# A change to a kernel

A Trainium2 kernel in raw Bass. Each change is traced through the code before it is run; then its result is given, and at the end why.

## The inputs

From the reference program:

~~~python
D_MODEL = 1024
BATCH = 1
SEQ = 256
DEPTH = 2
CHUNK = 64
Q_BLOCK = 128
EPS = 1e-6
N_MOD = 6
MLA_HEADS = 8
MLA_NOPE = 64
MLA_ROPE = 32
MLA_V = 64
Q_LORA = 256
KV_LORA = 128
ROPE_BASE = 10000.0
SB_HEADS = 8
SB_HEAD_DIM = 64
MLA_WIDTH = MLA_HEADS * MLA_V
SB_WIDTH = SB_HEADS * SB_HEAD_DIM
MIX_WIDTH = MLA_WIDTH + SB_WIDTH
IN_COLS = Q_LORA + KV_LORA + MLA_ROPE + 3 * SB_WIDTH
SPLIT_POINTS = (Q_LORA, Q_LORA + KV_LORA, Q_LORA + KV_LORA + MLA_ROPE,
                Q_LORA + KV_LORA + MLA_ROPE + SB_WIDTH,
                Q_LORA + KV_LORA + MLA_ROPE + 2 * SB_WIDTH)
D_FF = 2560
N_EXPERTS = 8
TOP_K = 2
D_FF_EXPERT = 3584
N_DENSE = (DEPTH + 1) // 2
N_MOE = DEPTH // 2
kernel_name = 'hymba_mla_stickbreaking_moe_adaln_chunk_causal'
_drawn_inputs = setup_inputs
def setup_inputs(seed: int = 0) -> dict:
    key = jax.random.key(seed)
    ks = jax.random.split(key, 24)
    f32 = jnp.float32
    def nrm(k, shape, scale):
        return jax.random.normal(k, shape, f32) * scale
    def gain(k, shape):
        return 1.0 + 0.1 * jax.random.normal(k, shape, f32)
    offset = jax.random.randint(ks[2], (BATCH, 1), 0, 64) * CHUNK
    positions = (offset + jnp.arange(SEQ, dtype=jnp.int32)[None, :]).astype(jnp.int32)
    return {
        'x': nrm(ks[0], (BATCH, SEQ, D_MODEL), 1.0),
        'c': nrm(ks[1], (BATCH, D_MODEL), 1.0),
        'positions': positions,
        'w_ada': nrm(ks[3], (DEPTH, D_MODEL, N_MOD * D_MODEL), 0.5 * D_MODEL ** -0.5),
        'b_ada': nrm(ks[4], (DEPTH, N_MOD * D_MODEL), 0.02),
        'g_mix': gain(ks[5], (DEPTH, D_MODEL)),
        'g_ffn': gain(ks[6], (DEPTH, D_MODEL)),
        'w_in': nrm(ks[7], (DEPTH, D_MODEL, IN_COLS), D_MODEL ** -0.5),
        'g_q_lat': gain(ks[8], (DEPTH, Q_LORA)),
        'w_uq': nrm(ks[9], (DEPTH, Q_LORA, MLA_HEADS * (MLA_NOPE + MLA_ROPE)), Q_LORA ** -0.5),
        'g_kv_lat': gain(ks[10], (DEPTH, KV_LORA)),
        'w_ukv': nrm(ks[11], (DEPTH, KV_LORA, MLA_HEADS * (MLA_NOPE + MLA_V)), KV_LORA ** -0.5),
        'g_grp_mla': gain(ks[12], (DEPTH, MLA_WIDTH)),
        'g_grp_sb': gain(ks[13], (DEPTH, SB_WIDTH)),
        'w_out': nrm(ks[14], (DEPTH, MIX_WIDTH, D_MODEL), MIX_WIDTH ** -0.5),
        'w_ff_gate': nrm(ks[15], (N_DENSE, D_MODEL, D_FF), D_MODEL ** -0.5),
        'w_ff_up': nrm(ks[16], (N_DENSE, D_MODEL, D_FF), D_MODEL ** -0.5),
        'w_ff_down': nrm(ks[17], (N_DENSE, D_FF, D_MODEL), D_FF ** -0.5),
        'w_router': nrm(ks[18], (N_MOE, D_MODEL, N_EXPERTS), D_MODEL ** -0.5),
        'b_router': nrm(ks[19], (N_MOE, N_EXPERTS), 0.01),
        'w_ex_gate': nrm(ks[20], (N_MOE, N_EXPERTS, D_MODEL, D_FF_EXPERT), D_MODEL ** -0.5),
        'w_ex_up': nrm(ks[21], (N_MOE, N_EXPERTS, D_MODEL, D_FF_EXPERT), D_MODEL ** -0.5),
        'w_ex_down': nrm(ks[22], (N_MOE, N_EXPERTS, D_FF_EXPERT, D_MODEL), D_FF_EXPERT ** -0.5),
        'g_final': gain(ks[23], (D_MODEL,)),
    }
def setup_inputs(seed=0):
    import zlib
    import numpy as np
    out = dict(_drawn_inputs(seed))
    spreads = {}
    factors = {'g_q_lat': 3.918, 'b_router': 7.861}
    for name, (base, spread) in spreads.items():
        noise = np.random.default_rng([zlib.crc32(name.encode()), seed]).standard_normal(out[name].shape)
        drawn = base * np.exp(spread * noise) if base else spread * noise
        out[name] = __import__('jax').numpy.asarray(drawn.astype(out[name].dtype))
    for name, factor in factors.items():
        out[name] = (out[name] * factor).astype(out[name].dtype)
    return out
~~~

## The kernel

This version passes the check below. Parts that the changes do not touch are left out, as marked.

~~~python
import math
from contextlib import ExitStack
from itertools import islice
import numpy as np
import concourse.bass as bass
from concourse import mybir
ALU = mybir.AluOpType
ACT = mybir.ActivationFunctionType
AX = mybir.AxisListType
F32 = mybir.dt.float32
F32R = mybir.dt.float32r
I32 = mybir.dt.int32
U32 = mybir.dt.uint32
P = 128
EPS = 1e-6
# ... lines 16 to 28 left out
def trunk_kernel(nc, x_in, c_in, positions, w_ada, b_ada, g_mix, g_ffn, w_in, g_q_lat, w_uq, g_kv_lat,
                 w_ukv, g_grp_mla, g_grp_sb, w_out, w_ff_gate, w_ff_up, w_ff_down, w_router, b_router,
                 w_ex_gate, w_ex_up, w_ex_down, g_final, out):
    L, D, _ = w_ada.shape
    T = x_in.shape[1]
# ... lines 34 to 41 left out
    RH = RO // 2
    LAT = QL + KVL + RO
    FF = w_ff_gate.shape[2]
    E, FE = w_ex_gate.shape[1], w_ex_gate.shape[3]
    FC, EC = FF // 512, FE // 512
# ... lines 47 to 58 stand in the diff
        end(name, "split")
    def add_ff(kind, c, half):
        if kind == "down":
            r0 = c * 512 + half * 256
            stream.append((w_ff_down[0][r0:r0 + 256, :].rearrange("(k p) n -> p k n", p=P), 2, 1024, "split"))
        else:
            w = w_ff_gate if kind == "gate" else w_ff_up
            stream.append((k_rows(w[0], half, c * 512, 512), 4, 512, "split"))
        if half == 1:
            end((kind, c), "split")
    def ffn_order(chunks):
        o = []
        for c in range(chunks):
# ... lines 72 to 74 left out
        return o + [("down", chunks - 1, 0), ("down", chunks - 1, 1)]
    order = ffn_order(EC)
    ff_order = ffn_order(FC)
    chunks = [(0, c) for c in (0, 2, 1, 3, *range(4, 12))] + [(1, c) for c in (0, 1, 2, 3, 6, 7, 8, 9, 4, 5, 10, 11)]
    IN_FF = range(10, 20)
    ada_units = [(l, c, half) for l, c in chunks for half in range(2)]
# ... lines 81 to 83 left out
    for l in range(L):
        ada = iter(ada_units[8:2 * IN_FF.start] if l == 0 else ada_units[2 * IN_FF.stop:])
# ... lines 86 to 88 left out
        def add_half(w, c0, n, half):
            stream.append((k_rows(w, half, c0, n), 4, n, "split"))
        if l == 0:
# ... lines 92 to 102 left out
            end(("lat", l), "split")
            add_half(w_in[l], LAT + 2 * SW, SW, 1)
            end(("v", l), "split")
# ... lines 106 to 114 left out
        end(("q", l), "split")
        stream.append((w_uq[l].rearrange("(k p) n -> p k n", p=P), 2, H * QW, "pe"))
        end(("uq", l), "pe")
        if l == 1:
            add_half(w_in[l], LAT + SW, SW, 0)
            add_next_ada(1)
            stream.append((w_ukv[l].rearrange("(k p) n -> p k n", p=P), 1, 2 * MW, "pe"))
            end(("ukv", l), "pe")
            add_half(w_in[l], LAT + SW, SW, 1)
            end(("k", l), "split")
        else:
            add_half(w_in[l], LAT + SW, SW, 1)
            end(("k", l), "split")
            stream.append((w_ukv[l].rearrange("(k p) n -> p k n", p=P), 1, 2 * MW, "pe"))
            end(("ukv", l), "pe")
            add_next_ada(3)
        for c in range(2):
# ... lines 132 to 137 left out
            end(("out", l, c), "split")
        add_next_ada(2)
        if l == 0:
            n_ff = len(stream)
            done = 2 * IN_FF.start
            for j, u in enumerate(ff_order):
                add_ff(*u)
                for _ in range(ff_ada.get(j, 0)):
                    add_ada(*ada_units[done])
                    done += 1
            assert done == 2 * IN_FF.stop
# ... lines 149 to 158 stand in the diff
    at = {u: j for j, u in enumerate(order)}
    def sb_heads(i):
        return [i, i + 2, i + 4, i + 6] if i < 2 else [4 * ((i - 2) // 2) + (i - 2) % 2 + a for a in (0, 2)]
    assert NU % RAW == 0 and NU % SPLIT == 0
    PAIRS = E // 2
# ... lines 164 to 172 left out
    pair_at = {u: j for j, u in enumerate(pair_order)}
# ... lines 174 to 180 left out
    with ExitStack() as ctx:
        def sb(name, shape, dt=F32, where=None):
            return (where or ctx).enter_context(nc.sbuf_tensor(name, shape, dt))
        def sem(name):
            return ctx.enter_context(nc.semaphore(name))
        bank = [ctx.enter_context(nc.psum_tensor(f"bank{i}", [P, 512], F32)) for i in range(8)]
# ... lines 187 to 192 stand in the diff
        y = sb("y", [P, G, D])
        mixed = ExitStack()
        sel_s = sb("sel_s", [P, G, P], where=mixed)
        sel_ts = sb("sel_ts", [P, T], F32R, where=mixed)
        now_s = sb("now_s", [P, 4], where=mixed)
        w_slot = sb("w_slot", [P, 2], where=mixed)
        mixed.close()
        gate_m = sb("gate_m", [P, D])
        gate_f = sb("gate_f", [P, D])
        early = ExitStack()
        q_t = sb("q_t", [QW, H, T], where=early)
        k_t = sb("k_t", [QW, H, T], where=early)
        early.close()
        late = ExitStack()
        more_hi = sb("more_hi", [P, UNIT], F32R, where=late)
        more_lo = sb("more_lo", [P, UNIT], F32R, where=late)
        late.close()
# ... lines 210 to 214 left out
        before = sb("before", [P, P])
# ... lines 216 to 220 left out
        cols2 = sb("cols2", [P, 32])
# ... lines 222 to 227 left out
        summed = ExitStack()
        g_pre = sb("g_pre", [P, 512], where=summed)
        u_pre = sb("u_pre", [P, 512], where=summed)
        summed.close()
        ring_sum = sb("ring_sum", [P, 2, 512])
# ... lines 233 to 235 left out
        over = ExitStack()
# ... lines 237 to 250 left out
        here = ExitStack()
        q_tok = sb("q_tok", [P, G, H, QW], where=here)
        k_tok = sb("k_tok", [P, G, H, QW], where=here)
        here.close()
        sub = ExitStack()
        zm = sb("zm", [P, 3, 512], where=sub)
        keep = sb("keep", [P, 4, 512], where=sub)
        sub.close()
        hf = sb("hf", [P, KD, T], where=over)
        over.close()
        ffn = ExitStack()
# ... lines 262 to 264 left out
        norm_only = ExitStack()
        hfn = sb("hfn", [P, KD, T], where=norm_only)
        norm_only.close()
        ff_sum = sb("ff_sum", [P, len(IN_FF), 512], where=ffn)
        ffn.close()
        moe = ExitStack()
        routed = ExitStack()
        ys_hi = sb("ys_hi", [P, D], F32R, where=routed)
        ys_lo = sb("ys_lo", [P, D], F32R, where=routed)
        routed.close()
# ... lines 275 to 303 left out
        moe.close()
        pre = ExitStack()
# ... lines 306 to 314 left out
        pre.close()
        unit_in = [sem(f"unit_in{i}") for i in range(RAW)]
        small_in = sem("small_in"); pos_in = sem("pos_in"); x_in_s = sem("x_in_s")
        bias_in = sem("bias_in"); router_in = sem("router_in"); final_in = sem("final_in")
        hi_done = sem("hi_done"); lo_done = sem("lo_done")
        split_used = sem("split_used"); plain_used = sem("plain_used")
# ... lines 321 to 327 stand in the diff
        z_ready = sem("z_ready"); zm_done = sem("zm_done"); ln_done = sem("ln_done"); keep_done = sem("keep_done")
        cs_ready = sem("cs_ready"); w_done = sem("w_done"); stick_done = sem("stick_done"); pv_done = sem("pv_done")
        osb_done = sem("osb_done")
        latn_done = sem("latn_done"); lat_tp = sem("lat_tp"); latt_done = sem("latt_done")
        kv_act = sem("kv_act"); qtok_done = sem("qtok_done"); vmla_done = sem("vmla_done"); qkrot_done = sem("qkrot_done")
        qk_tp = sem("qk_tp"); qt_act = sem("qt_act"); qt_dve = sem("qt_dve")
        s_ready = sem("s_ready"); max_done = sem("max_done"); p_done = sem("p_done"); p_tp = sem("p_tp")
# ... lines 335 to 360 left out
        def unit_view(n):
            _, k, cols, _ = stream[n]
            return raw[:, n % RAW, 0:k * cols].rearrange("p (k n) -> p k n", k=k)
        pair_hi = [w_hi[:, i, :] for i in range(SPLIT)] + [more_hi[:, :], fifth_hi[:, :]]
        pair_lo = [w_lo[:, i, :] for i in range(SPLIT)] + [more_lo[:, :], fifth_lo[:, :]]
        def unit_wait(eng, n):
# ... lines 367 to 376 stand in the diff
            sp.dma_start(rows2[0:8, :], c_in.rearrange("b (r p) -> (b r) p", p=P)).then_inc(small_in, 16)
            sp.dma_start(rows2[8:12, :], g_q_lat.rearrange("l (r p) -> (l r) p", p=P)).then_inc(small_in, 16)
            sp.dma_start(rows2[12:14, :], g_kv_lat).then_inc(small_in, 16)
            sp.dma_start(rows2[14:22, :], g_grp_mla.rearrange("l (r p) -> (l r) p", p=P)).then_inc(small_in, 16)
            sp.dma_start(rows2[22:30, :], g_grp_sb.rearrange("l (r p) -> (l r) p", p=P)).then_inc(small_in, 16)
            sp.dma_start(rows1[0:nb, :], r1).then_inc(small_in, 16)
            sp.dma_start(rows1[nb:nb + 16, :], g_mix.rearrange("l (r p) -> (l r) p", p=P)).then_inc(small_in, 16)
            sp.dma_start(rows1[nb + 16:nb + 32, :], g_ffn.rearrange("l (r p) -> (l r) p", p=P)).then_inc(small_in, 16)
            with nc.allow_non_contiguous_dma(reason="256 positions, one to a partition"):
                sp.dma_start(pos_i[:, :], positions[0].rearrange("(g p) -> p g", p=P)).then_inc(pos_in, 16)
            for n in range(2):
                load(n)
            sp.dma_start(x[:, :, :], x_in[0].rearrange("(g p) d -> p g d", p=P)).then_inc(x_in_s, 16)
            bias = lambda l, part: b_ada[l:l + 1, part * D:(part + 1) * D].to_broadcast([P, D])
            for n in range(2, N0):
                if n == 17:
                    for part, t in ((2, gate_m), (5, gate_f)):
                        sp.dma_start(t[:, :], bias(0, part)).then_inc(bias_in, 16)
                if n == n_ff + 8:
                    sp.wait_ge(x_done, 4)
                    sp.dma_start(gate_m[:, :], bias(1, 2)).then_inc(bias_in, 16)
                if n == n_second + RAW + 1:
                    sp.wait_ge(x_done, 8)
                    sp.dma_start(gate_f[:, :], bias(1, 5)).then_inc(bias_in, 16)
                load(n)
            def load_expert_unit(n, kind, c, half, e):
                slot = n % RAW
                if kind == "down":
                    r0 = c * 512 + half * 256
                    src = w_ex_down[0, bass.ds(e, 1), r0:r0 + 256, :].rearrange("o (p k) n -> p (o k) n", p=P)
                    dst = raw[:, slot, :].rearrange("p (k n) -> p k n", k=2)
                else:
                    w = w_ex_gate if kind == "gate" else w_ex_up
                    src = w[0, bass.ds(e, 1), half * 512:(half + 1) * 512, c * 512:(c + 1) * 512].rearrange(
                        "o (k p) n -> p (o k) n", p=P)
                    dst = raw[:, slot, :].rearrange("p (k n) -> p k n", k=4)
                sp.dma_start(dst, src).then_inc(unit_in[slot], 16)
            def load_pair(done, of_l, of_s, first=False):
                at_s = []
                for j, (who, kind, c, half) in enumerate(pair_order):
                    if who == "S" and not at_s:
# ... lines 418 to 424 stand in the diff
            sp.dma_start(final_gain[:, :], g_final.rearrange("(o d) -> o d", o=1).to_broadcast([P, D])).then_inc(final_in, 16)
            sp.dma_start(wr[:, :, :], w_router[0].rearrange("(k p) e -> p k e", p=P)).then_inc(router_in, 16)
            sp.dma_start(br[:, :], b_router[0:1, :].to_broadcast([P, E])).then_inc(router_in, 16)
            def expert_at(q, least):
                sp.wait_ge(order_ready, 1)
                return sp.value_load(order_i[0:1, bass.ds(q, 1)], min_val=least, max_val=E - 1)
            load_pair(0, 0, lambda: expert_at(1, 1), first=True)
            with sp.Fori(1, PAIRS) as p:
                load_pair(p * PU, expert_at(p * 2, 1), lambda: expert_at(p * 2 + 1, 1))
            sp.wait_ge(place_done, 1)
            more = sp.value_load(full_i[0:1, 0:1])
            with sp.If(more > P):
                with sp.Fori(0, E) as q:
                    e = expert_at(q, 0)
                    for j, (kind, c, half) in enumerate(order):
                        sp.wait_ge(lo_done, q * NU + (S0 + E * NU + j - RAW + 1))
                        load_expert_unit(N0 + j, kind, c, half, e)
            for g in range(G):
                sp.wait_ge(fin_y, g + 1)
                sp.dma_start(out[0, g * P:(g + 1) * P, :], y[:, g, :]).then_inc(out_done, 16)
            sp.wait_ge(out_done, 16 * G)
        @block.gpsimd
        def _(pool):
# ... lines 448 to 470 left out
            def then(ins):
                ins.then_inc(pool_turn, 1)
# ... lines 473 to 479 left out
            then(pool.tensor_scalar(turns[:, 1, :, :], turns[:, 0, :, :], 0.25, None, ALU.add))
            then(pool.tensor_scalar(turns[:, :, :, :], turns[:, :, :, :], ROUND, None, ALU.add))
            then(pool.tensor_scalar(turns[:, :, :, :], turns[:, :, :, :], -ROUND, None, ALU.add))
            for i in range(2):
                for j, part in enumerate(TURN):
                    src = ang[:, :, :] if j == 0 else rest[:, i, :, :]
                    then(pool.tensor_scalar(trig[:, 0, :, :], turns[:, i, :, :], -part, None, ALU.mult))
                    then(pool.tensor_tensor(rest[:, i, :, :], trig[:, 0, :, :], src, ALU.add))
            then(pool.tensor_scalar(rest[:, 1, :, :], rest[:, 1, :, :], float(np.pi / 2), None, ALU.add))
# ... lines 489 to 492 left out
                pool.tensor_copy(cos2[:, :, 0, half], trig[:, 1, :, :]).then_inc(trig2, 1)
                pool.tensor_scalar(sin2[:, :, 0, half], trig[:, 0, :, :], -1.0 if i == 0 else 1.0, None, ALU.mult).then_inc(trig2, 1)
            pool.memset(fold[:, :], 0.0).then_inc(pool_own, 1)
            for i in range(2):
# ... lines 497 to 502 stand in the diff
            def link(ins):
                ins.then_inc(act_own, 1)
                own[0] += 1
                act_e.wait_ge(act_own, own[0])
            def hi(s):
                n = units_of["split"][s]
                words = stream[n][1] * stream[n][2]
                unit_wait(act_e, n)
# ... lines 511 to 517 left out
            def evacuate(m, dst, gain, shift):
                for k in range(KD):
                    if k % 2 == 0:
                        act_e.wait_ge(h_tp, 4 * m + k // 2 + 1)
                    src = bank[k // 2][:, (k % 2) * T:(k % 2 + 1) * T]
                    if shift is None:
                        act_e.activation(dst[:, k, :], src, ACT.Copy, scale=gain(k)).then_inc(hf_done, 1)
                    else:
                        act_e.activation(dst[:, k, :], src, ACT.Identity, bias=shift(k), scale=gain(k)).then_inc(hf_done, 1)
# ... lines 527 to 536 left out
            for l in range(L):
# ... lines 538 to 551 left out
                if l == 0:
# ... lines 553 to 568 left out
                    act_e.wait_ge(mod_done, 2)
# ... lines 570 to 575 left out
                else:
                    act_e.wait_ge(mod_done, 4 * l + 2)
# ... lines 578 to 603 left out
                for b in range(3):
                    col = 8 + 2 * l + b if b < 2 else 12 + l
                    src = bank[0][:, b * T:(b + 1) * T] if b < 2 else bank[1][:, 0:T]
                    act_e.activation(lat_t[:, b, :], src, ACT.Copy, scale=cols2[:, col:col + 1]).then_inc(latt_done, 1)
                out_of_psum(0)
                out_of_psum(1)
                act_e.wait_ge(plain_used, ends["uq", l])
# ... lines 611 to 620 left out
                act_e.wait_ge(plain_used, ends["ukv", l])
# ... lines 622 to 637 left out
                for i in range(6 + 2):
                    if i < 6:
# ... lines 640 to 647 left out
                        act_e.wait_ge(max_done, t + 1)
# ... lines 649 to 669 left out
                evacuate(m + 1, hf, lambda k: cols2[:, (14 + 4 * l + k if k < 4 else 22 + 4 * l + k - 4):][:, 0:1], None)
# ... lines 671 to 680 left out
                act_e.wait_ge(mod_done, 4 * l + 4)
                evacuate(m + 2, hfn if l == 0 else hfm, gcol(1), scol(1))
                if l == 0:
                    for j, (kind, c, half) in enumerate(ff_order):
# ... lines 685 to 717 left out
            def keep_selection(i, n, ready, dst, done):
                act_e.wait_ge(ready, n + 1)
                act_e.activation(dst[:, :], bank[0][:, 0:T], ACT.Copy).then_inc(done, 1)
                act_e.activation(w_slot[:, i:i + 1], bank[0][:, T:T + 1], ACT.Copy).then_inc(done, 1)
            def pair(p):
# ... lines 723 to 741 left out
                for j, u in enumerate(pair_order):
# ... lines 743 to 788 left out
            def rest_of_expert(q):
# ... lines 790 to 795 left out
                for j, u in enumerate(order):
# ... lines 797 to 831 left out
        def _(dve):
            own = [0]
            def link(ins):
                ins.then_inc(dve_own, 1)
                own[0] += 1
                dve.wait_ge(dve_own, own[0])
            def lo(s):
                n = units_of["split"][s]
                words = stream[n][1] * stream[n][2]
                dve.wait_ge(hi_done, s + 1)
                dve.tensor_tensor(w_lo[:, s % SPLIT, 0:words], raw[:, n % RAW, 0:words],
                                  w_hi[:, s % SPLIT, 0:words].bitcast(F32), ALU.subtract).then_inc(lo_done, 1)
            nsq = [0]
            def variance(cols):
                nsq[0] += cols[-1][1]
                dve.wait_ge(sq_done, nsq[0])
                for i, (a, b, w) in enumerate(cols):
                    ins = dve.tensor_scalar(squares[:, a:b], squares[:, a:b], 1.0 / w, EPS, ALU.mult, ALU.add)
                    if i + 1 < len(cols):
                        link(ins)
                ins.then_inc(var_done, 1)
            def split_operand(m, src, parts=range(4)):
                for j in parts:
                    dve.wait_ge(hf_done, 8 * m + 2 * j + 2)
                    part = slice(2 * j, 2 * j + 2)
                    dve.tensor_copy(h_hi[:, part, :], src[:, part, :]).then_inc(h_done, 1)
                    dve.wait_ge(h_done, 8 * m + 2 * j + 1)
                    dve.tensor_tensor(h_lo[:, part, :], src[:, part, :], h_hi[:, part, :].bitcast(F32),
# ... lines 860 to 864 left out
            def first_mod(half, done):
# ... lines 866 to 868 left out
                dve.tensor_tensor(mod[:, 0, 0, 0, ks], at[:, c0:c0 + 4], cols1[:, c0:c0 + 4], ALU.add).then_inc(done, 1)
                link(dve.tensor_tensor(modt[:, 0, ks], at[:, c1:c1 + 4], cols1[:, c1:c1 + 4], ALU.add))
                dve.scalar_tensor_tensor(out=mod[:, 0, 0, 1, ks], in0=modt[:, 0, ks], scalar=1.0,
                                         in1=cols1[:, 96 + 4 * half:96 + 4 * half + 4], op0=ALU.add, op1=ALU.mult).then_inc(done, 1)
            def mod_shift(l, i, b, c0):
                p0 = l * 48 + 24 * i
                dve.tensor_tensor(mod[:, l, i, 0, :], bank[b][:, c0:c0 + KD], cols1[:, p0:p0 + KD], ALU.add).then_inc(mod_done, 1)
            def mod_gain(l, i, b, c0):
                p0 = l * 48 + 24 * i + KD
                gcol = 96 + 16 * i + 8 * l
                link(dve.tensor_tensor(modt[:, i, :], bank[b][:, c0:c0 + KD], cols1[:, p0:p0 + KD], ALU.add))
                dve.scalar_tensor_tensor(out=mod[:, l, i, 1, :], in0=modt[:, i, :], scalar=1.0,
                                         in1=cols1[:, gcol:gcol + KD], op0=ALU.add, op1=ALU.mult).then_inc(mod_done, 1)
            def gate_half(b, r, gate, half, bias, biases):
                dve.wait_ge(crossed, r + 1)
                dve.wait_ge(bias_in, 16 * biases)
                c = slice(half * 512, (half + 1) * 512)
                dve.tensor_tensor(gate[:, c], bias, bank[b][:, :], ALU.add).then_inc(gate_done, 1)
# ... lines 887 to 893 stand in the diff
                if r not in IN_FF:
                    dst = ring_sum[:, r % 2, :]
                    if r >= 2 and half == 0:
                        dve.wait_ge(crossed, r - 1)
                else:
                    dst = ff_sum[:, r - IN_FF.start, :]
                for k in range(4):
                    ck = cols2[:, 4 * half + k:4 * half + k + 1]
                    if half == 0 and k == 0:
                        ins = dve.tensor_scalar(dst, w[:, k, :], ck, None, ALU.mult)
                    else:
                        ins = dve.scalar_tensor_tensor(out=dst, in0=w[:, k, :], scalar=ck, in1=dst, op0=ALU.mult, op1=ALU.add)
                    if k < 3:
                        link(ins)
                ins.then_inc(vec_used, 1)
                if half == 0:
                    dve.wait_ge(vec_used, vec[0])
            def add_gated(gate, used, ready, product, halves=(0, 1)):
                for c in halves:
                    for g in range(G):
# ... lines 914 to 920 left out
                        dve.tensor_tensor(x[:, g, cs], x[:, g, cs], product(i % 2), ALU.add).then_inc(x_done, 1)
            dve.wait_ge(cols_tp, 1)
            dve.tensor_copy(cols1[:, :], bank[0][:, 0:P]).then_inc(cols_done, 1)
            dve.tensor_copy(cols2[:, 0:30], bank[0][:, P:P + 30]).then_inc(cols_done, 1)
            dve.wait_ge(cols_done, 2)
            for _ in range(2):
                sum_unit()
            variance([(0, 2, D)])
            normalise(0)
            for _ in range(2):
                sum_unit()
            s = 0
            for l in range(L):
                m = ONE_LAYER * l
                RM = 4 if l == 0 else IN_FF.stop
                if l == 0:
                    lo(s); s += 1
                    dve.wait_ge(crossed, 2)
# ... lines 939 to 941 left out
                    for _ in range(2):
                        sum_unit()
                        lo(s); s += 1
                    sum_unit()
                    sum_unit()
                    lo(s); s += 1
                    dve.wait_ge(crossed, 4)
                    first_mod(1, mod_done)
# ... lines 950 to 952 left out
                    sum_unit()
                else:
                    variance([(0, 2, D)])
                    normalise(4 * l)
                    dve.wait_ge(crossed, IN_FF.stop)
                    for i in range(2):
                        mod_shift(1, i, 2, 2 * KD * i)
# ... lines 960 to 962 left out
                    for _ in range(2):
                        lo(s); s += 1
                        sum_unit()
# ... lines 966 to 975 left out
                sum_unit()
                for g in range(G):
# ... lines 978 to 982 left out
                    link(dve.tensor_tensor(kr, ra, rb, ALU.add))
# ... lines 984 to 988 left out
                sum_unit()
                if l == 0:
                    sum_unit()
# ... lines 992 to 996 left out
                for g in range(G):
# ... lines 998 to 1003 left out
                    own[0] += 2
                    link(dve.tensor_tensor(rot_a[:, g, :, :], qr, cb, ALU.mult))
                    dve.tensor_tensor(qr, rot_a[:, g, :, :], rot_b[:, g, :, :], ALU.add).then_inc(qkrot_done, 1)
                if l == 0:
# ... lines 1008 to 1015 stand in the diff
                    dve.tensor_copy(k_tok[:, 1, 4 * i:4 * i + 4, 0:HD], kv[:, :, 0:HD]).then_inc(qkrot_done, 1)
                    dve.tensor_copy(v_mla[:, 1, i * 256:(i + 1) * 256].rearrange("p (h c) -> p h c", c=HD),
                                    kv[:, :, HD:P]).then_inc(vmla_done, 1)
                if l == 1:
# ... lines 1020 to 1024 left out
                for i in range(6 + 2):
                    if 1 <= i <= 6:
# ... lines 1027 to 1030 left out
                        dve.scalar_tensor_tensor(out=kb, in0=zm[:, j % 3, :], scalar=0.0, in1=kb, op0=ALU.max,
                                                 op1=ALU.add).then_inc(keep_done, 1)
# ... lines 1033 to 1038 left out
                    if i < 6:
# ... lines 1040 to 1045 left out
                        dve.tensor_tensor(zm[:, i % 3, :].rearrange("p (h q) -> p h q", q=w),
                                          bank[0][:, :].rearrange("p (h q) -> p h q", q=w),
                                          strict[:, 0:w].rearrange("p (o q) -> p o q", o=1).to_broadcast([P, n, w]),
                                          ALU.add).then_inc(zm_done, 1)
# ... lines 1050 to 1053 left out
                        w = 512 // heads
                        c0 = 4 * i if i < 2 else H + 2 * (i - 2)
                        pr = probs[:, i % 2, :].rearrange("p (h k) -> p h k", k=w)
                        mk = chunked[:, T - w:T].rearrange("p (o k) -> p o k", o=1).to_broadcast([P, heads, w])
                        link(dve.tensor_tensor(pr, bank[4][:, :].rearrange("p (h k) -> p h k", k=w), mk, ALU.add))
# ... lines 1059 to 1069 stand in the diff
                        dve.wait_ge(p_tp, t + 1)
                        if j >= 2:
                            dve.wait_ge(mpv_done, t - 1)
                        dve.tensor_copy(probs_t[:, j % 2, :], bank[5][:, :]).then_inc(pt_done, 1)
                dve.wait_ge(p_done, 16 * (l + 1))
# ... lines 1075 to 1082 left out
                for g in range(G):
                    dve.tensor_copy(y[:, g, MW:], bank[2 + g][:, :]).then_inc(osb_done, 1)
                variance([(0, 4, MW)])
                dve.wait_ge(rstd_done, 4 * l + 3)
                for g in range(G):
# ... lines 1088 to 1093 stand in the diff
                lo(s); s += 1
                sum_unit()
                sum_unit()
                dve.wait_ge(gate_done, 2 if l == 0 else 6)
                for c in range(2):
                    add_gated(gate_m, (ends["out", l, 0], ends["out", l, 1]), {0: 5 * l + 1, 2: 5 * l + 2},
                              lambda i: probs[:, i, :], (c,))
                    if (l, c) == (0, 0):
                        dve.wait_ge(crossed, 10)
# ... lines 1103 to 1108 left out
                if l == 0:
# ... lines 1110 to 1125 left out
                    for j, (kind, c, half) in enumerate(ff_order):
                        if j >= FF_FIRST:
                            lo(s); s += 1
                        for _ in range(ff_ada.get(j, 0)):
                            sum_unit()
# ... lines 1131 to 1138 left out
                    dve.wait_ge(gate_done, 4)
                    add_gated(gate_f, (ends["down", FC - 1],) * 2, {0: 3, 1: 4, 2: 5},
                              lambda i: act[:, 2 * i:2 * i + 2, :].rearrange("p a t -> p (a t)"))
            def lo_of(n, hi, lo, hi_at):
                dve.wait_ge(hi_done, hi_at)
                dve.tensor_tensor(lo, raw[:, (N0 + n) % RAW, :], hi.bitcast(F32), ALU.subtract).then_inc(lo_done, 1)
# ... lines 1145 to 1153 left out
            link(dve.tensor_tensor(logits[:, :, :], bank[6][:, 0:G * E].rearrange("p (g e) -> p g e", e=E),
                                   br[:, :].rearrange("p (o e) -> p o e", o=1).to_broadcast([P, G, E]), ALU.add))
            for g in range(G):
                ins = dve.max(top[:, g, :], logits[:, g, :])
                own[0] += 1
                ins.then_inc(dve_own, 1)
            dve.wait_ge(dve_own, own[0])
            for g in range(G):
                ins = dve.max_index(topi[:, g, :], top[:, g, :], logits[:, g, :])
                own[0] += 1
                ins.then_inc(dve_own, 1)
# ... lines 1165 to 1167 left out
            for g in range(G):
                for i in range(2):
                    ins = dve.tensor_scalar(hot[:, g, i, :], slot_no[:, 0:E], topf[:, g, i:i + 1], None, ALU.is_equal)
                    own[0] += 1
                    ins.then_inc(dve_own, 1)
            dve.wait_ge(dve_own, own[0])
            dve.tensor_tensor(chosen[:, :, :], hot[:, :, 0, :], hot[:, :, 1, :], ALU.add).then_inc(ch_done, 1)
            dve.wait_ge(re_done, 1)
            link(dve.tensor_scalar(tw[:, :, 2], tw[:, :, 1], 1.0, None, ALU.add))
            link(dve.reciprocal(tw[:, :, 2], tw[:, :, 2]))
            link(dve.tensor_tensor(tw[:, :, 3], tw[:, :, 1], tw[:, :, 2], ALU.mult))
            for g in range(G):
                link(dve.tensor_scalar(comb[:, g, :], hot[:, g, 0, :], tw[:, g, 2:3], None, ALU.mult))
                link(dve.scalar_tensor_tensor(out=comb[:, g, :], in0=hot[:, g, 1, :], scalar=tw[:, g, 3:4],
                                              in1=comb[:, g, :], op0=ALU.mult, op1=ALU.add))
# ... lines 1183 to 1185 left out
            def scratch(*shape):
                n = math.prod(shape)
                v = ring_sum[:, :, :].rearrange("p a n -> p (a n)")[:, words[0]:words[0] + n]
# ... lines 1189 to 1199 left out
            link(dve.scalar_tensor_tensor(out=slots, in0=by_expert(chosen[:, :, :]), scalar=-ABSENT,
                                          in1=bank[5][:, 0:G * E].rearrange("p (g e) -> p e g", g=G),
                                          op0=ALU.mult, op1=ALU.add))
            link(dve.tensor_scalar(slots, slots, ABSENT, None, ALU.add))
            def select(slot, done):
                for g in range(G):
                    dve.tensor_scalar(sel[:, g, :], slot_no[:, :], slot[:, g:g + 1], None, ALU.is_equal).then_inc(done, 1)
# ... lines 1207 to 1215 left out
            link(dve.scalar_tensor_tensor(out=key, in0=table[:, :, 5], scalar=float(E), in1=slot_no[:, 0:E], op0=ALU.mult,
                                          op1=ALU.add))
# ... lines 1218 to 1221 left out
            link(dve.tensor_reduce(rank, under, AX.X, ALU.add))
            link(dve.tensor_scalar(spot, rank, PAIRS - 0.5, 1.0 - E, ALU.is_ge, ALU.mult))
            link(dve.scalar_tensor_tensor(out=spot, in0=rank, scalar=2.0, in1=spot, op0=ALU.mult, op1=ALU.add))
            link(dve.tensor_tensor(pick, across_row(spot), across_col(slot_no[:, 0:n7]), ALU.is_equal))
            for j in range(COLS):
                ins = dve.tensor_tensor(parts[:, :, j, :], pick, across_row(table[:, 1:E, j]), ALU.mult)
                own[0] += 1
                ins.then_inc(dve_own, 1)
            dve.wait_ge(dve_own, own[0])
            link(dve.tensor_reduce(place[:, 1:E, :], parts, AX.X, ALU.add))
# ... lines 1232 to 1235 left out
            for i, cap in enumerate((P, HALF)):
                link(dve.tensor_scalar(place[:, E + i:2 * E:2, 0:G], place[:, i:E:2, 0:G], float(-cap), None, ALU.add))
# ... lines 1238 to 1264 left out
            def add_rows(n):
                for i in range(4):
# ... lines 1267 to 1271 left out
                    else:
                        dve.tensor_tensor(a, bank[4 + i][:, :], a, ALU.add).then_inc(acc_done, 1)
            def pair(p):
# ... lines 1275 to 1292 left out
                for j, u in enumerate(pair_order):
# ... lines 1294 to 1332 left out
            def add_sum(done):
                dve.wait_ge(gate_done, 8)
                gb = gate_f[:, :].rearrange("p (o d) -> p o d", o=1).to_broadcast([P, G, D])
                dve.tensor_tensor(acc[:, :, :], acc[:, :, :], gb, ALU.mult).then_inc(fin_acc, 1)
                dve.wait_ge(fin_acc, done + 1)
                dve.tensor_tensor(x[:, :, :], x[:, :, :], acc[:, :, :], ALU.add).then_inc(fin_acc, 1)
                dve.wait_ge(fin_acc, done + 2)
# ... lines 1340 to 1342 left out
            for i in range(4):
# ... lines 1344 to 1348 left out
                dve.tensor_tensor(x[:, g, cs], x[:, g, cs], acc[:, g, cs], ALU.add).then_inc(fin_x, 1)
# ... lines 1350 to 1355 left out
            def rest_add_rows(n):
                for i in range(4):
# ... lines 1358 to 1360 left out
                    dve.scalar_tensor_tensor(out=a, in0=bank[6 + i % 2][:, :], scalar=w_before[:, g:g + 1], in1=a,
                                             op0=ALU.mult, op1=ALU.add).then_inc(x_acc, 1)
            def rest_of_expert(q):
# ... lines 1364 to 1373 left out
                for j, u in enumerate(order):
# ... lines 1375 to 1425 left out
        def _(pe):
# ... lines 1427 to 1430 left out
                return mm(o, ll, rh, start=False, stop=last, skip_group_check=True)
            plain = [0]
            def plain_unit():
                n = units_of["pe"][plain[0]]
                plain[0] += 1
# ... lines 1436 to 1443 stand in the diff
                    for j in range(4):
                        last = mm(bank[b][:, c0 + j:c0 + j + 1], src[:, j * P:(j + 1) * P], ones[:, 0:1], start=fresh,
                                  stop=True, skip_group_check=True)
                last.then_inc(crossed, 1)
            s = [0]
            def split_unit():
                n = units_of["split"][s[0]]
                _, k, cols, _ = stream[n]
                sl = s[0] % SPLIT
                s[0] += 1
                pe.wait_ge(lo_done, s[0])
# ... lines 1455 to 1513 left out
            pe.wait_ge(cols_done, 2)
            across(0, 7, 0)
            transposes(0, 2)
            across(1, 7, 8)
            normed = 0
            for l in range(L):
                m = ONE_LAYER * l
                RM = 4 if l == 0 else IN_FF.stop
                normed += 2
                if l > 0:
                    for n in range(8):
                        across(12 + n, 2, 4 * n)
                    pe.wait_ge(mod_done, 8)
                    transposes(m, normed)
                if l == 0:
# ... lines 1529 to 1532 left out
                    across(2, 0, LAT + 4, fresh=False)
                    columns_half(6, 0, between=lambda: across(3, 0, LAT + 12, fresh=False))
# ... lines 1535 to 1537 left out
                else:
# ... lines 1539 to 1541 left out
                    across(RM, 6)
# ... lines 1543 to 1555 left out
                for g in range(G):
                    bq = 2 if g == 0 else 0
                    for i, (a, w) in enumerate(((0, 5 * QW), (5 * QW, 3 * QW))):
# ... lines 1559 to 1561 left out
                last.then_inc(plain_used, 1)
                if l == 1:
                    across(RM + 1, 7)
                    pe.wait_ge(gate_done, 6)
                    columns_half(6, 0)
                else:
                    def mixing_gates():
                        pe.wait_ge(qk_done, 2)
                        across(RM, 4)
                        across(RM + 1, 5)
# ... lines 1572 to 1579 left out
                last.then_inc(plain_used, 1)
                if l == 1:
                    columns_half(6, 1)
                else:
                    pe.wait_ge(gate_done, 2)
                for i in range(8):
                    src = q_tok if i < 4 else k_tok
# ... lines 1587 to 1595 left out
                    for a in range(2):
                        for g in range(G):
                            last = pe.transpose(bank[(4 + i) % 8][0:QW, a * T + g * P:a * T + (g + 1) * P],
                                                src[:, g, 2 * (i % 4) + a, :], ident[:, :])
# ... lines 1600 to 1602 left out
                for i in range(6 + 3):
                    t = 6 * l + i
                    if i < 6:
                        if i >= 1:
                            pe.wait_ge(zm_done, t)
                        for a, h in enumerate(sb_heads(i)):
# ... lines 1609 to 1613 left out
                        if i >= 1:
                            pe.wait_ge(max_done, t)
                        for a in range(4 if i < 2 else 2):
                            h = 4 * i + a if i < 2 else 2 * (i - 2) + a
                            g, w = (0, P) if i < 2 else (1, T)
# ... lines 1619 to 1627 stand in the diff
                        pe.wait_ge(keep_done, t + 1)
                        if j >= 1:
                            pe.wait_ge(w_done, t)
                        kb = keep[:, j if j < 2 else 2 + j % 2, :]
                        last = mm(bank[1][:, :], from_here[:, :], kb, start=True, stop=j < 2, skip_group_check=True)
                        if j >= 2:
                            for a, h in enumerate(sb_heads(j)):
# ... lines 1635 to 1641 left out
                        for a in range(4):
                            last = pe.transpose(bank[5][:, a * P:(a + 1) * P], probs[:, j % 2, a * P:(a + 1) * P],
                                                ident[:, :])
                        last.then_inc(p_tp, 1)
                    if 2 <= i <= 7:
# ... lines 1647 to 1654 stand in the diff
                            else:
                                h, g, kb = 2 * (j - 2) + a // 2, 1, a % 2
                            last = mm(bank[6 + g][:, h * HD:(h + 1) * HD], probs_t[:, j % 2, a * P:(a + 1) * P],
                                      v_mla[:, kb, h * HD:(h + 1) * HD], start=(h == 0 and kb == 0), stop=(kb == g),
                                      skip_group_check=True)
                        last.then_inc(mpv_done, 1)
                    if i >= 3:
# ... lines 1662 to 1664 left out
                        for a, h in enumerate(sb_heads(j)):
# ... lines 1666 to 1670 left out
                                for g in range(G):
                                    last = mm(bank[2 + g][:, h * HD:(h + 1) * HD],
                                              sticks[:, j % 2, a * T + g * P:a * T + (g + 1) * P],
                                              v_sb[:, 0, h * HD:(h + 1) * HD], start=(j == 2 and a == 0 and g == 0),
                                              stop=True, skip_group_check=True)
# ... lines 1676 to 1681 stand in the diff
                    across(8, 0, 0)
                    across(9, 0, 4)
                    pe.wait_ge(mod_done, 4)
                else:
                    across(RM + 2, 0)
                    across(RM + 3, 1)
                    pe.wait_ge(gate_done, 8)
                normed += 2
                transposes(m + 2, normed)
                if l == 0:
                    for c in range(FC + 1):
# ... lines 1693 to 1699 left out
                        if c > 0:
                            pe.wait_ge(a_done, 2 * c)
                            cc = c - 1
                            for pair in range(2):
                                if c == FC and pair == 1:
                                    pe.wait_ge(silu_done, 2 * FC)
                                    across(10, 0)
                                    across(11, 1)
# ... lines 1708 to 1777 left out
            def pair(p):
                def unit(u):
                    j = pair_at[u]
                    pe.wait_ge(lo_done, p * PU + (S0 + j + 1))
# ... lines 1782 to 1810 left out
                def fold_s(c):
                    pe.wait_ge(gate_kept, p * EC + (c + 1))
                    pe.wait_ge(up_kept, p * EC + (c + 1))
                    for i, pre in enumerate((g_pre, u_pre)):
# ... lines 1815 to 1908 left out
            def rest_of_expert(q):
                def unit(u):
                    j = at[u]
                    pe.wait_ge(lo_done, q * NU + (S0 + E * NU + j + 1))
# ... lines 1913 to 1972 left out
_INS = ["x", "c", "positions", "w_ada", "b_ada", "g_mix", "g_ffn", "w_in", "g_q_lat", "w_uq", "g_kv_lat", "w_ukv",
        "g_grp_mla", "g_grp_sb", "w_out", "w_ff_gate", "w_ff_up", "w_ff_down", "w_router", "b_router", "w_ex_gate",
        "w_ex_up", "w_ex_down", "g_final"]
def kernel(**inputs):
# ... lines 1977 to 1980 left out
    for name in _INS:
        a = np.ascontiguousarray(inputs[name])
        arrays[f"in_{name}"] = a
        args.append(nc.dram_tensor(f"in_{name}", a.shape, mybir.dt.from_np(a.dtype), kind="ExternalInput").ap())
# ... lines 1985 to 1989 left out
~~~

## The check

Each version is built for the chip and then run in the instruction-level simulator with its race detector on. The run must end, and the outputs must be finite and agree with the reference within bounds. A version can fail by a data race, a semaphore race, a deadlock, NaN or inf, wrong values, a read of memory that it has not written, or a refusal by the build. The simulator fills memory that was never written with NaN and refuses most reads of bytes that still belong to an earlier tile. The race detector takes semaphore waits and drains, with what follows from them, as order. Queue order serves between TensorE's matmuls and transposes, except in the row-tile case below; on another engine it does not order a compute instruction's write after an earlier compute instruction's read, whatever the distance. It also counts as data races, when nothing orders them, two engines on one PSUM bank and 32-partition quadrant, reads included; two matmuls from different row tiles of one tiling mode into one bank and quadrant; and two Pool instructions in which different Q7 cores both read or both write the same 16 partitions, the cores being counted from each operand's start partition. A wait on an engine's compute instruction covers its earlier compute instructions. Most reads of SBUF or PSUM bytes last written under another tensor's name are refused, padding included.

## Change 1, to the kernel above

~~~diff
--- before.py
+++ after.py
@@ -47,12 +47,14 @@
     assert (L, G, KD, H, E) == (2, 2, 8, 8, 8) and MW == H * HD and KVL == P and QL == 2 * P
     stream = []
     ends = {}
+    POOL_SUMS = [(0, 6), (0, 7)]
     def end(name, use):
         ends[name] = sum(s[3] == use for s in stream)
     def k_rows(w, half, c0, n):
         return w[half * 512:(half + 1) * 512, c0:c0 + n].rearrange("(k p) n -> p k n", p=P)
     def add_ada(l, c, half):
-        stream.append((k_rows(w_ada[l], half, c * 512, 512), 4, 512, "dve"))
+        use = "pool" if (l, c) in POOL_SUMS else "dve"
+        stream.append((k_rows(w_ada[l], half, c * 512, 512), 4, 512, use))
     def add_cols(name, w, c0, n):
         for half in range(2):
             stream.append((k_rows(w, half, c0, n), 4, n, "split"))
@@ -149,10 +151,11 @@
             n_second = len(stream)
     N0 = len(stream)
     split_at = {}
-    counts = {"split": 0, "pe": 0, "dve": 0}
+    counts = {"split": 0, "pe": 0, "dve": 0, "pool": 0}
     for n, s in enumerate(stream):
         split_at[n] = counts[s[3]]
         counts[s[3]] += 1
+    sums_of_dve = [r for r, c in enumerate(chunks) if c not in POOL_SUMS]
     units_of = {use: [n for n, s in enumerate(stream) if s[3] == use] for use in counts}
     S0 = counts["split"]
     NU = len(order)
@@ -187,6 +190,9 @@
         raw = sb("raw", [P, RAW, UNIT])
         w_hi = sb("w_hi", [P, SPLIT, UNIT], F32R)
         w_lo = sb("w_lo", [P, SPLIT, UNIT], F32R)
+        unused = ExitStack()
+        pool_sum = sb("pool_sum", [P, 2, 512], where=unused)
+        unused.close()
         fifth_hi = sb("fifth_hi", [P, UNIT], F32R)
         fifth_lo = sb("fifth_lo", [P, UNIT], F32R)
         x = sb("x", [P, G, D])
@@ -321,7 +327,7 @@
         consts = sem("consts"); c_silu = sem("c_silu"); cols_tp = sem("cols_tp"); cols_done = sem("cols_done")
         angles = sem("angles"); trig_done = sem("trig_done"); trig2 = sem("trig2")
         early_mod = sem("early_mod"); late_rows = sem("late_rows"); pool_turn = sem("pool_turn")
-        vec_used = sem("vec_used"); crossed = sem("crossed"); mod_done = sem("mod_done"); gate_done = sem("gate_done")
+        vec_used = sem("vec_used"); pool_sums = sem("pool_sums"); crossed = sem("crossed"); mod_done = sem("mod_done"); gate_done = sem("gate_done")
         sq_done = sem("sq_done"); var_done = sem("var_done"); rstd_done = sem("rstd_done"); y_done = sem("y_done")
         h_tp = sem("h_tp"); hf_done = sem("hf_done"); h_done = sem("h_done")
         lat_done = sem("lat_done"); vsb_done = sem("vsb_done"); qk_done = sem("qk_done")
@@ -367,10 +373,20 @@
             eng.wait_ge(unit_in[n % RAW], 16 * (n // RAW + 1))
         @block.sync
         def _(sp):
+            def wait_freed(old):
+                use, count = stream[old][3], split_at[old] + 1
+                if use == "split":
+                    sp.wait_ge(lo_done, count)
+                elif use == "pe":
+                    sp.wait_ge(plain_used, count)
+                elif use == "dve":
+                    sp.wait_ge(vec_used, count)
+                else:
+                    sp.wait_ge(pool_sums, 4 * count)
             def load(n):
                 if n >= RAW:
                     old = n - RAW
-                    sp.wait_ge({"split": lo_done, "pe": plain_used, "dve": vec_used}[stream[old][3]], split_at[old] + 1)
+                    wait_freed(old)
                 sp.dma_start(unit_view(n), stream[n][0]).then_inc(unit_in[n % RAW], 16)
             r1 = b_ada.rearrange("l (r p) -> (l r) p", p=P)
             nb = L * 6 * KD
@@ -418,7 +434,7 @@
                         at_s.append(of_s())
                     if first and j < RAW:
                         old = N0 + j - RAW
-                        sp.wait_ge({"split": lo_done, "pe": plain_used, "dve": vec_used}[stream[old][3]], split_at[old] + 1)
+                        wait_freed(old)
                     else:
                         sp.wait_ge(lo_done, done + (S0 + j - RAW + 1))
                     load_expert_unit(N0 + j, kind, c, half, of_l if who == "L" else at_s[0])
@@ -497,6 +513,20 @@
                 pool.wait_ge(pool_own, n + 1 + i)
                 pool.affine_select(out=fold[:, :], in_=fold[:, :], compare_op=ALU.not_equal, fill=1.0, base=-HALF * i,
                                    pattern=[[-1, HALF]], channel_multiplier=1).then_inc(pool_own if i == 0 else fold_ready, 1)
+            pool.wait_ge(cols_done, 2)
+            for j, n in enumerate(units_of["pool"]):
+                i, half = j // 2, j % 2
+                w = unit_view(n)
+                unit_wait(pool, n)
+                for k in range(4):
+                    ck = cols2[:, 4 * half + k:4 * half + k + 1]
+                    if half == 0 and k == 0:
+                        ins = pool.tensor_scalar(pool_sum[:, i, :], w[:, k, :], ck, None, ALU.mult)
+                    else:
+                        pool.wait_ge(pool_sums, 8 * i + 4 * half + k)
+                        ins = pool.scalar_tensor_tensor(out=pool_sum[:, i, :], in0=w[:, k, :], scalar=ck,
+                                                        in1=pool_sum[:, i, :], op0=ALU.mult, op1=ALU.add)
+                    ins.then_inc(pool_sums, 1)
         @block.scalar
         def _(act_e):
             own = [0]
@@ -887,7 +917,7 @@
             vec = [0]
             def sum_unit():
                 n = units_of["dve"][vec[0]]
-                r, half = vec[0] // 2, vec[0] % 2
+                r, half = sums_of_dve[vec[0] // 2], vec[0] % 2
                 vec[0] += 1
                 w = unit_view(n)
                 unit_wait(dve, n)
@@ -1008,8 +1038,6 @@
                     gate_half(4, RM, gate_m, 0, gate_m[:, 0:512], 2 + l)
                     gate_half(5, RM + 1, gate_m, 1, gate_m[:, 512:1024], 2 + l)
                 lo(s); s += 1
-                if l == 0:
-                    sum_unit()
                 dve.wait_ge(plain_used, ends["ukv", l])
                 for i in range(2):
                     kv = bank[i][:, :].rearrange("p (h c) -> p h c", c=P)
@@ -1059,11 +1087,6 @@
                         dve.tensor_reduce(neg_max[:, c0:c0 + heads], pr, AX.X, ALU.max, negate=True).then_inc(max_done, 1)
                     if i == 3 or (i == 4 and l == 0):
                         lo(s); s += 1
-                    if i < 3 and l == 0:
-                        sum_unit()
-                    if i == 3 and l == 0:
-                        dve.wait_ge(crossed, 8)
-                        mod_shift(0, 1, 7, 0)
                     if 1 <= i <= 6:
                         j = i - 1
                         t = 6 * l + j
@@ -1088,6 +1111,9 @@
                     for i in range(2):
                         part = y[:, g, i * 512:(i + 1) * 512]
                         dve.tensor_scalar(part, part, rstd[:, 2 * g + i:2 * g + i + 1], None, ALU.mult).then_inc(y_done, 1)
+                if l == 0:
+                    dve.wait_ge(crossed, 8)
+                    mod_shift(0, 1, 4, 0)
                 split_operand(m + 1, hf)
                 sum_unit()
                 sum_unit()
@@ -1436,8 +1462,13 @@
                 unit_wait(pe, n)
                 return unit_view(n)
             def across(r, b, c0=None, fresh=True):
-                pe.wait_ge(vec_used, 2 * r + 2)
-                src = ff_sum[:, r - IN_FF.start, :] if r in IN_FF else ring_sum[:, r % 2, :]
+                if r in sums_of_dve:
+                    pe.wait_ge(vec_used, 2 * sums_of_dve.index(r) + 2)
+                    src = ff_sum[:, r - IN_FF.start, :] if r in IN_FF else ring_sum[:, r % 2, :]
+                else:
+                    i = POOL_SUMS.index(chunks[r])
+                    pe.wait_ge(pool_sums, 8 * i + 8)
+                    src = pool_sum[:, i, :]
                 if c0 is None:
                     last = mm(bank[b][:, :], ones[:, :], src, start=True, stop=True)
                 else:
@@ -1619,9 +1650,10 @@
                             last = mm(bank[4][:, a * w:(a + 1) * w], q_t[:, h, g * P:(g + 1) * P], k_t[:, h, 0:w],
                                       start=(a == 0), stop=True, skip_group_check=True)
                         last.then_inc(s_ready, 1)
-                    if l == 0 and i == 3:
-                        across(6, 7, 0)
-                        across(7, 7, 4)
+                    if l == 0 and i == 6:
+                        pe.wait_ge(max_done, 6)
+                        across(6, 4, 0)
+                        across(7, 4, 4)
                     if 1 <= i <= 6:
                         j = i - 1
                         t = 6 * l + j
@@ -1647,8 +1679,6 @@
                         j = i - 2
                         t = 6 * l + j
                         pe.wait_ge(pt_done, t + 1)
-                        if l == 0 and j == 2:
-                            pe.wait_ge(mod_done, 3)
                         for a in range(4):
                             if j < 2:
                                 h, g, kb = 4 * j + a, 0, 0
@@ -1676,6 +1706,8 @@
                         last.then_inc(pv_done, 1)
                 normed += 4
                 transposes(m + 1, normed)
+                if l == 0:
+                    pe.wait_ge(mod_done, 3)
                 rows_product(4, 512, m + 1, by_group=True)
                 rows_product(6, 512, by_group=True)
                 if l == 0:
~~~

### Trace

1. The diff in order.
   - `POOL_SUMS = [(0, 6), (0, 7)]`, and `add_ada` marks those units "pool".
   - `counts` gains "pool"; `sums_of_dve` is new.
   - `pool_sum` [P, 2, 512] is allocated in a closed stack ahead of `fifth_hi`.
   - Semaphore `pool_sums` is new.
   - `wait_freed` replaces two dictionary waits on SP.
   - Pool gains a loop over `units_of["pool"]`.
   - `sum_unit` takes r from `sums_of_dve`.
   - DVE loses one `sum_unit` before the kv copies, three in the attention loop and the `mod_shift` at i == 3. A `mod_shift(0, 1, 4, 0)` now stands before `split_operand(m + 1, hf)`.
   - `across` picks its source and semaphore by r.
   - PE moves across(6) and across(7) from bank 7 at i == 3 to bank 4 at i == 6, behind `max_done` 6. Its `mod_done` 3 wait moves from j == 2 to after `transposes(m + 1, normed)`.

2. Indices. `chunks` for layer 0 is 0, 2, 1, 3, 4, 5, 6, 7, ..., so r = 6 is (0,6) and r = 7 is (0,7). `sums_of_dve` = 0..5, 8, 9, 10, .... For r = 5 `across` waits `vec_used` 12; for r = 8 the index is 6 and the wait is 14; for r = 23 the index is 21 and the wait is 44. DVE increments once per unit, two units per r, so these agree. `chunks` inside `ffn_order` is a local parameter.

3. Do the four removed DVE calls correspond to r = 6 and 7? Printed calls in layer 0: 2 + 2 before the loop, 2 in the short loop, 2 more, which makes 8 units and matches `crossed` 4. Then one before the else branch, one ahead of the kr loop, and two around `if l == 0`, which makes 12, ending r = 5. The removed call is the 13th, and i = 0, 1, 2 give 14 to 16. The next printed pair starts r = 8. The counts line up.

4. Ring reuse. r = 8 writes `ring_sum[:, 0]`, last read by across(4). The code waits `crossed` r - 1 = 7, which is stronger than the 5 needed. Could it deadlock? DVE reaches it after waiting `crossed` 8, and PE issues across(7) at i == 6 without needing anything DVE issues after the loop. No cycle there.

5. Pool loop, i = 0. half 0, k = 0 writes without a wait and raises to 1. k = 1 waits 0 + 0 + 1 = 1, k = 3 waits 3. half 1, k = 0 waits 4, k = 3 waits 7 and raises to 8. For i = 1, k = 0 has no wait but writes another row of `pool_sum`; k = 1 waits 9, the last waits 15 and gives 16. All operands start at partition 0, so core k stays on its own 16 partitions. The Trainium skill, GPSIMD Engine Reference, warns that consecutive Pool instructions are no barrier between cores; here no core reads another's partitions, and each dependent step waits anyway. `cols2` columns 0 to 7 come from DVE, covered by `cols_done` 2.

6. Are the operands legal? All are SBUF F32: `raw`, `cols2`, `pool_sum`. No PSUM is touched, which the skill forbids to GpSimd. `tensor_scalar` and `tensor_tensor` already run on Pool; `scalar_tensor_tensor` on Pool is new here. The Trainium skill does not say whether the engine takes it. That leaves some risk of a refusal, but nothing printed shows one.

7. Raw slots. The Pool reads `unit_view(n)` after `unit_wait`. SP reuses the slot after `pool_sums` >= 4 * count: first pool unit 4, last 16, each reached by that unit's fourth instruction. The later load of a slot cannot raise `unit_in` before the Pool has passed its wait. The other uses keep their old semaphores. The printed tail of Pool's earlier work does not depend on these units.

8. Memory of `pool_sum`: 2 * 512 * 4 = 4096 bytes, under `fifth_hi`, `UNIT` words (2048, from k * cols = 4 * 512) or 8192 bytes. `fifth_hi` serves `pair_hi`, used after layer 1. PE's reads raise `crossed` 8, DVE waits it before `mod_done` 3 and 4, and ScalarE waits `mod_done` 4 and later ones before it can write `fifth_hi`. Only Pool writes `pool_sum` before PE reads it. The overlay is ordered, and it adds no space.

9. Bank 4 at PE i == 6. Scores for i = 5 are the last in bank 4. DVE reads them in the `link`ed `tensor_tensor`, then raises `max_done` to 6 with the reduce. PE waits 6 before writing columns 0 to 7. DVE i = 5 needs no PE work from i = 6, so the wait resolves. Transposes of probabilities use bank 5, mpv banks 6 and 7, pv banks 2 and 3, sums bank 1. Does ScalarE read bank 4? Its lines are left out, but it waits `max_done` for values DVE placed in `probs`, and PE already rewrites bank 4 on `max_done` alone.

10. Bank 4 afterwards. `mod_shift(0, 1, 4, 0)` waits `crossed` 8, which is across(7) complete, and reads columns 0:8 as written at 0 and 4. `transposes(m + 1, ...)` fills banks 0 to 3, as `evacuate` reads `bank[k // 2]`. PE waits `mod_done` 3 before `rows_product(4, ...)`. `mod_done` stands at 2 after `first_mod(1, mod_done)`, so 3 is this increment alone. The transposes need `y_done`, raised before `mod_shift`, so PE and DVE do not circle.

11. Waits lost with the removed blocks. The sums held `link` waits that covered earlier DVE reads. In the loop, the printed lines read `zm` at i = j + 1 and rewrite it at i = j + 3; the `link` on `pr` at every i < 6 lies between. `probs` slot i % 2 is reduced at i and rewritten at i + 2, with the `link` at i + 1 between. PE lost `vec_used` 16 and `mod_done` 3: layer 1 has neither and walks the same loop, and the remaining `pt_done`, `keep_done` and `max_done` waits name their own buffers. `mod_done` 3 had guarded bank 7 against mpv at j == 2, which no longer holds modulation sums.

12. Start of the layer 0 loop. `zm` overlays `q_tok` and `k_tok`; DVE's first `zm` write follows PE's scores through the bank 0 read, and PE has transposed both by then after `qkrot_done`. The removed sums were not part of that chain.

13. Weighing. No hazard survives. The riskiest new access is across(6) writing bank 4 after DVE's last score read, closed by `pe.wait_ge(max_done, 6)`, with the reuse by `rows_product` closed by `pe.wait_ge(mod_done, 3)`. The residual doubt is the Pool's `scalar_tensor_tensor` at build, and hidden lines. The forecast is that the version passes.

Verdict before the run: it passes the check (chance of passing: 82 in 100).

### Result

The version was refused by the build.

~~~text
ValueError: I-1545: Engine Pool is invalid for TensorScalarPtr instruction. Must be DVE. A scalar_tensor_tensor runs only on the Vector engine (DVE), and the compiler refuses the program. Use nc.vector.scalar_tensor_tensor
  line 2019, in kernel: trunk_kernel(nc, *args, out)
  line 462, in trunk_kernel: @block.gpsimd
  line 527, in _: ins = pool.scalar_tensor_tensor(out=pool_sum[:, i, :], in0=w[:, k, :], scalar=ck,
~~~

## Trying a fix

The message refuses line 527, `pool.scalar_tensor_tensor(...)` in Change 1's Pool loop, as a TensorScalarPtr instruction that runs only on DVE. Step 6 named the form as a risk but kept it. The first `pool.tensor_scalar` with the pointer scalar `ck`, built at half 0, k 0, was passed before that line. A repair can keep the sums on Pool by forming each later term with a `tensor_scalar` product and a `tensor_tensor` add, both accepted there. The product needs storage, and both orders need waits: the add after the product, and the next product after the add that read the old one. A third row of `pool_sum` and a semaphore of its own supply these while `pool_sums` keeps four increments a unit, so the waits on SP and PE stay right. No other printed Pool line uses the refused form.

~~~diff
--- before.py
+++ after.py
@@ -192,5 +192,5 @@
         w_lo = sb("w_lo", [P, SPLIT, UNIT], F32R)
         unused = ExitStack()
-        pool_sum = sb("pool_sum", [P, 2, 512], where=unused)
+        pool_sum = sb("pool_sum", [P, 3, 512], where=unused)
         unused.close()
         fifth_hi = sb("fifth_hi", [P, UNIT], F32R)
@@ -332,4 +332,5 @@
         h_tp = sem("h_tp"); hf_done = sem("hf_done"); h_done = sem("h_done")
         lat_done = sem("lat_done"); vsb_done = sem("vsb_done"); qk_done = sem("qk_done")
+        pool_terms = sem("pool_terms")
         z_ready = sem("z_ready"); zm_done = sem("zm_done"); ln_done = sem("ln_done"); keep_done = sem("keep_done")
         cs_ready = sem("cs_ready"); w_done = sem("w_done"); stick_done = sem("stick_done"); pv_done = sem("pv_done")
@@ -515,4 +516,5 @@
                                    pattern=[[-1, HALF]], channel_multiplier=1).then_inc(pool_own if i == 0 else fold_ready, 1)
             pool.wait_ge(cols_done, 2)
+            terms = 0
             for j, n in enumerate(units_of["pool"]):
                 i, half = j // 2, j % 2
@@ -525,6 +527,8 @@
                     else:
                         pool.wait_ge(pool_sums, 8 * i + 4 * half + k)
-                        ins = pool.scalar_tensor_tensor(out=pool_sum[:, i, :], in0=w[:, k, :], scalar=ck,
-                                                        in1=pool_sum[:, i, :], op0=ALU.mult, op1=ALU.add)
+                        pool.tensor_scalar(pool_sum[:, 2, :], w[:, k, :], ck, None, ALU.mult).then_inc(pool_terms, 1)
+                        terms += 1
+                        pool.wait_ge(pool_terms, terms)
+                        ins = pool.tensor_tensor(pool_sum[:, i, :], pool_sum[:, 2, :], pool_sum[:, i, :], ALU.add)
                     ins.then_inc(pool_sums, 1)
         @block.scalar
~~~

Both Pool forms have already built. `pool_terms` runs to 14 and orders each add after its product; the existing `pool_sums` wait orders the next product after that add. A unit's fourth `pool_sums` increment still follows its last read of `raw`. The three rows take 6144 bytes, inside `fifth_hi`'s likely 8192, and the existing chain to ScalarE covers the third row. The extra semaphore and a fault in the moved bank 4 work, hidden by the refusal, remain the risks; passing is more likely. Chance of passing: 82 in 100.

The patched version passed the check.

The run confirms that the split product and add cure the refusal, and that the version passes the build, the simulator and the race detector; it was not run on a chip. The sums stay on Pool, and nothing of the change is given up. The waits on `pool_terms` and the third row came in together, so the run does not show which of them is needed. ScalarE's first write of `fifth_hi` stands in left-out lines, so that the third row is free in time rests on the run and not on printed code. No other printed Pool line needs mending.

## Why change 1 failed

An instruction must be one that its engine can run, whatever its operands, memory and waits. The build's message gives the rule for this form. Before the change these sums were formed in `sum_unit` on `dve`, where the fused form is accepted, and that placement alone kept the lines legal.

On a chip. The build refuses this version, so no program exists and nothing reaches a chip.

The trace in hindsight. Step 6 asked the right question about `scalar_tensor_tensor` on Pool and then left it at "nothing printed shows one". Step 13 reduced it to a "residual doubt" beside "No hazard survives". Acceptance of `tensor_scalar` and `tensor_tensor` on Pool does not carry over to the fused form.

The printed code gave a warning, though not a proof. In the Pool block the `TURN` loop needs a multiply by a constant followed by an add, and writes it as `pool.tensor_scalar(trig[:, 0, :, :], ..., ALU.mult)` and then `pool.tensor_tensor(rest[:, i, :, :], ..., ALU.add)`. Every printed `scalar_tensor_tensor` in the kernel before the change is called on `dve`. That contrast made the new call the least supported line of the change, and it deserved more weight than a residual doubt.

Step 12 names one overlay too many. `q_tok` holds 2 * 8 * 96 = 1536 words a partition and `zm` holds 3 * 512 = 1536, so `zm`, allocated first after `here.close()`, lies on `q_tok` and not on `k_tok`, and it is `keep` that lies on `k_tok`. The refusal does not turn on this.

The recounted numbers in steps 2, 3, 4, 5, 7 and 8 agree with the printed code.

To carry over. When work moves from DVE to Pool, check each instruction kind for legality on Pool, not only its operands: by the message, `scalar_tensor_tensor` is refused there, while the patched version builds with `tensor_scalar` followed by `tensor_tensor`.
